# A change to a kernel

A Trainium2 kernel in raw Bass. Each change is traced through the code before it is run; then its result is given, and at the end why.

## The inputs

From the reference program:

~~~python
D_MODEL = 1024
BATCH = 1
SEQ = 1024
DEPTH = 2
GRID_W = 64
CTX_LEN = 256
HEAD_DIM = 64
ATT_WIDTH = D_MODEL // 2
ATT_HEADS = ATT_WIDTH // HEAD_DIM
LRU_WIDTH = D_MODEL // 2
LRU_BLOCKS = 8
LRU_BLOCK = LRU_WIDTH // LRU_BLOCKS
LRU_CONV = 4
LRU_PAD = (2, 1)
LRU_C = 8.0
IN_WIDTH_EVEN = 3 * ATT_WIDTH + 2 * LRU_WIDTH
WIN_ROWS_MAX = 8
WIN_COLS = 16
Q_ROWS = 2
SC_WIDTH = D_MODEL
SC_CONV = 3
SC_PAD = (1, 1)
FFN_HIDDEN = ((8 * D_MODEL + 3 * 256 - 1) // (3 * 256)) * 256
N_EVEN = (DEPTH + 1) // 2
N_ODD = DEPTH // 2
EPS = 1e-6
kernel_name = "hybrid_na_rglru_shortconv_dit"
_drawn_inputs = setup_inputs
def setup_inputs(seed: int = 0) -> dict:
    key = jax.random.key(seed)
    ks = iter(jax.random.split(key, 32))
    D = D_MODEL
    f32 = jnp.float32
    def nrm(shape, s):
        return s * jax.random.normal(next(ks), shape, f32)
    u = jax.random.uniform(next(ks), (N_EVEN, 2, LRU_WIDTH), f32, minval=0.9, maxval=0.999)
    p = u ** (1.0 / LRU_C)
    lam = jnp.log(p) - jnp.log1p(-p)
    return {
        "x": nrm((BATCH, SEQ, D), 1.0),
        "c": nrm((BATCH, D), 1.0),
        "ctx": nrm((BATCH, CTX_LEN, D), 1.0),
        "c_ctx": nrm((D,), 1.0),
        "mod_w": nrm((DEPTH, D, 6 * D), D ** -0.5),
        "mod_b": nrm((DEPTH, 6 * D), 0.02),
        "norm1_g": 1.0 + nrm((DEPTH, D), 0.05),
        "norm2_g": 1.0 + nrm((DEPTH, D), 0.05),
        "ffn_w_gu": nrm((DEPTH, D, 2 * FFN_HIDDEN), D ** -0.5),
        "ffn_w_down": nrm((DEPTH, FFN_HIDDEN, D), FFN_HIDDEN ** -0.5),
        "e_w_in": nrm((N_EVEN, D, IN_WIDTH_EVEN), D ** -0.5),
        "e_w_out": nrm((N_EVEN, ATT_WIDTH + LRU_WIDTH, D), (ATT_WIDTH + LRU_WIDTH) ** -0.5),
        "e_conv_w": nrm((N_EVEN, LRU_CONV, LRU_WIDTH), LRU_CONV ** -0.5),
        "e_conv_b": nrm((N_EVEN, LRU_WIDTH), 0.02),
        "e_lru_wr": nrm((N_EVEN, 2, LRU_BLOCKS, LRU_BLOCK, LRU_BLOCK), LRU_BLOCK ** -0.5),
        "e_lru_br": nrm((N_EVEN, 2, LRU_WIDTH), 0.02),
        "e_lru_wi": nrm((N_EVEN, 2, LRU_BLOCKS, LRU_BLOCK, LRU_BLOCK), LRU_BLOCK ** -0.5),
        "e_lru_bi": nrm((N_EVEN, 2, LRU_WIDTH), 0.02),
        "e_lru_lam": lam,
        "e_rpb": nrm((N_EVEN, ATT_HEADS, 2 * WIN_ROWS_MAX - 1, 2 * WIN_COLS - 1), 0.1),
        "o_w_in": nrm((N_ODD, D, 3 * SC_WIDTH), D ** -0.5),
        "o_conv_w": nrm((N_ODD, SC_CONV, SC_WIDTH), SC_CONV ** -0.5),
        "o_w_out": nrm((N_ODD, SC_WIDTH, D), SC_WIDTH ** -0.5),
        "final_g": 1.0 + nrm((D,), 0.05),
    }
def setup_inputs(seed=0):
    import zlib
    import numpy as np
    out = dict(_drawn_inputs(seed))
    spreads = {}
    factors = {'norm2_g': 2.744, 'e_lru_br': 8.0, 'e_lru_bi': 8.0, 'e_rpb': 8.0}
    for name, (base, spread) in spreads.items():
        noise = np.random.default_rng([zlib.crc32(name.encode()), seed]).standard_normal(out[name].shape)
        drawn = base * np.exp(spread * noise) if base else spread * noise
        out[name] = jnp.asarray(drawn.astype(out[name].dtype))
    for name, factor in factors.items():
        out[name] = (out[name] * factor).astype(out[name].dtype)
    return out
~~~

## The kernel

This version passes the check below. Parts that the changes do not touch are left out, as marked.

~~~python
from contextlib import ExitStack
import concourse.bass as bass
from concourse import mybir
ALU = mybir.AluOpType
ACT = mybir.ActivationFunctionType
AX_X = mybir.AxisListType.X
F32 = mybir.dt.float32
F32R = mybir.dt.float32r
P = 128
EPS = 1e-6
FAR = 1e30
GRID = 64
HALF = 512
# ... lines 14 to 16 left out
        self.eng, self.sem, self.n, self.base = eng, sem, 0, 0
    def run(self, ins):
        ins.then_inc(self.sem, 1)
        self.n += 1
        self.eng.wait_ge(self.sem, self.base + self.n)
    def begin_loop(self, i, per):
        self.start, self.base, self.per = self.n, i * per, per
    def end_loop(self, rounds):
        assert self.n - self.start == self.per, (self.n - self.start, self.per)
        self.n, self.base = self.start + rounds * self.per, 0
def backbone(nc, t):
    x, context, out = t["x"], t["ctx"], t["out"]
    _, SEQ, D = x.shape
    CTX = context.shape[1]
    FT = D // P
    TT = SEQ // P
    CT = CTX // P
    KEYS = CTX + SEQ
    LT = t["e_conv_b"].shape[1] // P
    HID = t["ffn_w_down"].shape[1]
    ROUNDS = HID // (2 * P)
    _, HEADS, NR, NC = t["e_rpb"].shape
# ... lines 39 to 42 left out
    with es:
        def sem(name):
            return es.enter_context(nc.semaphore(name))
        def keep(name, shape, dt=F32):
            return es.enter_context(nc.sbuf_tensor(name, shape, dt))
        def at(kb, name, shape, dt=F32):
            with ExitStack() as s:
                if kb:
                    s.enter_context(nc.sbuf_tensor("below_" + name, [P, int(kb * 256)], F32))
                return s.enter_context(nc.sbuf_tensor(name, shape, dt))
        h_spill = nc.dram_tensor("h_spill", (P, FT, SEQ), F32, kind="Internal").ap()
        q_spill = nc.dram_tensor("q_spill", (LT, P, SEQ), F32, kind="Internal").ap()
# ... lines 55 to 63 stand in the diff
        v_raw = at(25, "v_raw", [P, TT + CT, P])
        y_f = at(32, "y_f", [P, LT, SEQ])
        r_f = at(48, "r_f", [P, LT, SEQ])
        pt_hi0 = at(64, "pt_hi0", [P, 4, 7, P], F32R)
        pt_lo0 = at(78, "pt_lo0", [P, 4, 7, P], F32R)
        low_ctx = at(92, "low_ctx", [P, HEADS * TT])
        low_all = at(92.25, "low_all", [P, HEADS * TT])
        sums = at(92.5, "sums", [P, HEADS * TT])
        inv = at(92.75, "inv", [P, HEADS * TT])
        inv_rows = at(93, "inv_rows", [P, HALF])
        act_hi = keep("act_hi", [P, FT, SEQ], F32R)
        mod_ring = at(0, "mod_ring", [P, 4, UNIT])
        mod_row = at(16, "mod_row", [2, 2, UNIT])
        act_lo = keep("act_lo", [P, FT, SEQ], F32R)
# ... lines 78 to 80 left out
        ident = keep("ident", [P, P])
        ones = keep("ones", [P, P])
# ... lines 83 to 93 left out
        zero = keep("zero", [P, 1])
# ... lines 95 to 103 left out
        normed = at(60, "normed", [P, 2, HALF])
        x_in = at(32, "x_in", [P, TT + CT, D])
# ... lines 106 to 112 stand in the diff
        hid_f = at(84, "hid_f", [P, 2, HALF])
        mod_in_f = at(88, "mod_in_f", [P, 2, UNIT])
        mod_acc_f = at(60, "mod_acc_f", [P, UNIT])
        z_hi = at(64, "z_hi", [P, 2, SEQ], F32R)
        z_lo = at(72, "z_lo", [P, 2, SEQ], F32R)
# ... lines 118 to 123 left out
        lru_r = at(0, "lru_r", [P, 2, KEYS])
        lru_i = at(10, "lru_i", [P, 2, KEYS])
        lru_q = at(20, "lru_q", [P, 2, KEYS])
        gate_w = at(30, "gate_w", [P, 4, P])
        mod_in_p = at(32, "mod_in_p", [P, 2, UNIT])
        mod_acc_p = at(44, "mod_acc_p", [P, UNIT])
        g_gelu = at(40, "g_gelu", [P, SEQ])
        qk_out = at(48, "qk_out", [P, 5, HALF])
        v_tok = at(48, "v_tok", [P, TT + CT, LT * P])
        x_pad = at(68, "x_pad", [P, KEYS + 6])
        x_conv = at(73.5, "x_conv", [P, KEYS])
        ctx_hi = at(80, "ctx_hi", [P, FT, CTX], F32R)
# ... lines 136 to 141 stand in the diff
        k_hi = at(8, "k_hi", [P, 2, KEYS], F32R)
        k_lo = at(18, "k_lo", [P, 2, KEYS], F32R)
# ... lines 144 to 152 stand in the diff
        bank_f = bank[:, :, :].rearrange("p b n -> p (b n)")
        def w_slot(s):
            return (w_hi4[:, s, :], w_lo4[:, s, :]) if s < 4 else (w_hi2[:, s - 4, :], w_lo2[:, s - 4, :])
        U_P = 0
        U_V = U_P + 4 * LT
        U_O = U_V + 4
# ... lines 159 to 172 left out
        s_hi, s_split = sem("unit_hi"), sem("unit_split")
# ... lines 174 to 181 left out
        s_s, s_rs, s_lru = sem("decay_ready"), sem("root_ready"), sem("lru_done")
        s_rfree = sem("lru_result_free")
# ... lines 184 to 193 stand in the diff
        s_sc, s_min, s_exp = sem("scores_done"), sem("min_ready"), sem("probs_ready")
# ... lines 195 to 201 stand in the diff
        s_sg, s_cg, s_t = sem("short_done"), sem("cg_ready"), sem("t_ready")
        s_zf, s_zh, s_z = sem("z_ready"), sem("z_hi_ready"), sem("z_split")
# ... lines 204 to 219 left out
        SPREAD = (6, 5, 7) + (6,) * 8
        PAR = dict(n1=0, n2=16, nf=32, conv_w=40, conv_b=56, br=60, bi=68, lam=76, short_w=84, c=108)
        def window(b):
            lo = [min(max(r - 4, 0), SEQ // GRID - 8) for r in (2 * b, 2 * b + 1)]
            return lo[0] * GRID, lo[0] != lo[1]
        V_TILES = TT + CT
        V_ORDER = list(range(TT, V_TILES)) + list(range(TT))
        STEPS = TT * HEADS
        BLOCKS = STEPS // 4
        LABELS = 6
# ... lines 230 to 243 stand in the diff
        def width(s):
            return MID if window(s % TT)[1] else HALF
# ... lines 246 to 248 left out
        def used_o(j):
            return s_out, j + 1
# ... lines 251 to 260 left out
        def _(sp):
            w_in, w_out = t["e_w_in"][0], t["e_w_out"][0]
            AW = LT * P
            def load_unit(u, parity, src):
# ... lines 265 to 269 left out
                if len(src.shape) == 3:
                    dst = dst.rearrange("p (k m) -> p k m", k=src.shape[1])
# ... lines 272 to 275 left out
            for src in (t["norm1_g"].rearrange("l (r c) -> (l r) c", c=P),
# ... lines 277 to 286 left out
                sp.dma_start(par_rows[r:r + src.shape[0], :], src).then_inc(s_par, 16)
                r += src.shape[0]
            assert r == 124
            sp.dma_start(b_rows[:], t["mod_b"].rearrange("l (r c) -> (l r) c", c=P)).then_inc(s_par, 16)
# ... lines 291 to 300 stand in the diff
            for c in range(2):
# ... lines 302 to 304 left out
            def load_mod(ring, layer, which, n, k):
                sp.wait_ge(s_macc, 8 * n + (k + 1))
# ... lines 307 to 317 stand in the diff
                        for a in range(2):
                            sp.dma_start(gate_w[64 * a:64 * a + 64, 2 * d + g, 64 * a:64 * a + 64],
                                         w[0, d, bass.ds(2 * i + a, 1)].rearrange("a p n -> p (a n)")).then_inc(s_gw, 16)
# ... lines 321 to 335 left out
            for k in range(FT):
# ... lines 337 to 344 stand in the diff
                for a in range(2):
                    half = slice(64 * a, 64 * a + 64)
                    sp.dma_start(k_to[half, :], k_spill[pair, 64 * hh:64 * hh + 64, :]).then_inc(s_hraw, 16)
                    sp.dma_start(q_to[half, :], q_spill[pair, 64 * hh:64 * hh + 64, :]).then_inc(s_hraw, 16)
            def load_values(pair):
# ... lines 350 to 356 stand in the diff
            load_head(0)
            load_bias(0)
            sp.wait_ge(s_hd, 1)
            load_head(1)
# ... lines 361 to 367 stand in the diff
            for head in range(2, HEADS):
                if head % 2 == 0:
                    sp.wait_ge(s_vp, head // 2)
                    load_values(head // 2)
# ... lines 372 to 383 stand in the diff
            def ffn_loads(layer, u0, i, mod=None):
                gu, down = t["ffn_w_gu"][layer], t["ffn_w_down"][layer]
                for j, off in enumerate((0, HID, P, HID + P)):
# ... lines 387 to 411 left out
        def _(pool):
            steps = Steps(pool, s_bstep)
            steps.run(nc.gpsimd.memset(ident[:], 0.0))
            nc.gpsimd.affine_select(out=ident[:], in_=ident[:], compare_op=ALU.not_equal, fill=1.0, base=0,
                                    pattern=[[-1, P]], channel_multiplier=1).then_inc(s_ident, 1)
# ... lines 417 to 423 stand in the diff
                w_hi, w_lo = w_slot(slot)
                pool.wait_ge(s_raw[parity], 8 * u + (16 - 8 * parity))
                if free is not None:
                    pool.wait_ge(*free)
                nc.gpsimd.tensor_tensor(w_hi, raw[:, parity, :], ones[:, 0:1].to_broadcast([P, UNIT]),
                                        ALU.mult).then_inc(s_hi, 1)
                pool.wait_ge(s_hi, u + 1)
                nc.gpsimd.tensor_tensor(w_lo, raw[:, parity, :], w_hi, ALU.subtract).then_inc(s_split, 1)
# ... lines 432 to 443 left out
            for i in range(1, LT):
                for j in range(4):
                    split(4 * i + j, j, j % 2, used_p(i - 1, j))
                    if j == 1 and i >= 2:
                        store_lru(i - 2)
            for j in range(4):
                split(U_V + j, j, j % 2, used_p(LT - 1, j))
# ... lines 451 to 483 stand in the diff
                nc.gpsimd.tensor_tensor(q_st[64:P, slot, :], q_from[64:P, :], q_st[64:P, slot, :], ALU.subtract).then_inc(s_hd, 1)
                pool.wait_ge(s_hd, head + 1)
            def split_values(pair):
                slot = pair % 2
# ... lines 488 to 516 stand in the diff
                for j in range(6):
                    split(6 * i + (U_F0 + j), j, j % 2, used_f(0, i - 1, j))
            for j in range(8):
                split(U_S + j, j % 4, j % 2, used_f(0, ROUNDS - 1, j) if j < 4 else used_s(0, j - 4))
# ... lines 521 to 529 left out
        def _(pe):
            def product(dst, w, x_hi, x_lo, first, last):
                w_hi, w_lo = w
                pe.matmul(dst, w_hi, x_hi, start=first, stop=False)
                pe.matmul(dst, w_lo, x_hi, start=False, stop=False)
                return pe.matmul(dst, w_hi, x_lo, start=False, stop=last)
# ... lines 536 to 641 left out
            for n, tt in enumerate(V_ORDER):
# ... lines 643 to 645 left out
                for k in range(FT):
                    w_hi, w_lo = w_slot(k // 2)
                    sl = slice((k % 2) * HALF, (k % 2 + 1) * HALF)
                    mm = product(bank[:, n % 4, :], (a_hi[:, k, c0:c0 + P], a_lo[:, k, c0:c0 + P]),
                                 w_hi[:, sl], w_lo[:, sl], k == 0, k == FT - 1)
                mm.then_inc(s_v, 1)
            pe.wait_ge(s_gatev, 3 + 12 * LT)
            mod_totals(LT - 1, mod_acc_p)
            pe.wait_ge(s_vev, V_TILES)
            def scores(s):
                hd, b = divmod(s, TT)
# ... lines 657 to 720 stand in the diff
                pe.wait_ge(s_split, U_O + half * FT + m + 1)
                w_hi, w_lo = w_slot(slot)
                sl = slice(half * HALF, (half + 1) * HALF)
                for n in range(FT):
                    k = (n + LT) % FT
                    if half * FT + m == 0 and k == 0:
                        pe.wait_ge(s_yl, BLOCKS)
                    w = (w_hi[:, k * P:(k + 1) * P], w_lo[:, k * P:(k + 1) * P])
                    mm = product(dst, w, act_hi[:, k, sl], act_lo[:, k, sl], n == 0, n == FT - 1)
# ... lines 730 to 816 left out
        def _(act):
# ... lines 818 to 855 left out
            for tt in range(TT + CT):
                src = x[0, tt * P:(tt + 1) * P, :] if tt < TT else context[0, (tt - TT) * P:(tt - TT + 1) * P, :]
# ... lines 858 to 863 left out
            for tt in range(TT + CT):
                dst = h[:, 0:4, tt * P:(tt + 1) * P] if tt < TT else ctx_t[:, 0:4, (tt - TT) * P:(tt - TT + 1) * P]
                act.wait_ge(s_turn, 2 * tt + 1)
                nc.scalar.copy(dst, bank[:, 2 * (tt % 2), :].rearrange("p (f c) -> p f c", c=P)).then_inc(s_xpa, 1)
            act.wait_ge(s_xpa, TT + CT)
# ... lines 869 to 875 stand in the diff
                rms(n)
            for c in range(2):
                act.wait_ge(s_modmm, 4 + FT * (c + 1))
                for a in range(2):
                    nc.scalar.copy(mod_row[:, c, a * HALF:(a + 1) * HALF], bank[0:2, 2 * c + a, :]).then_inc(s_modrow, 1)
# ... lines 881 to 888 left out
            with act.Fori(0, LT) as i:
# ... lines 890 to 914 left out
                for g in range(12):
                    m, lo = g // 3, (g % 3) * HALF
# ... lines 917 to 927 left out
                for d in range(2):
                    sp = sp4[:, bass.ds(i + d * LT, 1)]
                    nc.scalar.activation(lru_r[:, d, :], lru_r[:, d, :], ACT.Exp, bias=sp, scale=sp).then_inc(s_s, 1)
# ... lines 931 to 933 left out
                    nc.scalar.activation(lru_q[:, d, :], lru_q[:, d, :], ACT.Sqrt).then_inc(s_rs, 1)
            act.wait_ge(s_qk, 16 + 80 * LT)
            for n, tt in enumerate(V_ORDER):
                act.wait_ge(s_v, n + 1)
                nc.scalar.copy(v_tok[:, tt, :], bank[:, n % 4, :]).then_inc(s_vev, 1)
                act.wait_ge(s_vev, n + 1)
                act.dma_start(v_spill[:, tt, :], v_tok[:, tt, :]).then_inc(s_vst, 16)
            def exps(s):
                w = width(s) + CTX
                act.wait_ge(s_min, s + 1)
                nc.scalar.activation(probs[s % 3][:, 0:w], probs[s % 3][:, 0:w], ACT.Exp, bias=low_all[:, s:s + 1], scale=-1.0,
# ... lines 945 to 959 stand in the diff
                if g:
                    act.wait_ge(s_yf, g)
                nc.scalar.copy(inv_rows[rows, :], bank[rows, 7, :]).then_inc(s_invr, 1)
# ... lines 963 to 977 stand in the diff
                q0 = 4 * ROUNDS * layer
# ... lines 979 to 1015 left out
        def _(dve):
# ... lines 1017 to 1059 left out
            def update(n0, idx, gate):
                half, m = divmod(idx, FT)
                dve.wait_ge(s_out, n0 + idx + 1)
                dst = h[:, m, half * HALF:(half + 1) * HALF]
                V.scalar_tensor_tensor(out=dst, in0=bank[:, 4 + m % 2, :], scalar=mods[:, gate, m:m + 1], in1=dst,
                                       op0=ALU.mult, op1=ALU.add).then_inc(s_hup, 1)
            def mod_unit(n, k, ring, acc):
# ... lines 1067 to 1070 left out
                else:
                    dve.wait_ge(s_macc, 8 * n + (k + 2))
                    ins = V.scalar_tensor_tensor(out=acc[:], in0=ring[:, k % 2, :], scalar=cond[:, k, 0:1], in1=acc[:],
# ... lines 1074 to 1153 left out
            def convolve(i):
                dve.wait_ge(s_projev, 10 * i + 10)
                for j in range(4):
                    w = par[:, bass.ds(i + (PAR["conv_w"] + j * LT), 1)]
                    for part, (src, dst, n) in enumerate(((0, 0, CTX), (CTX + 3, CTX, SEQ))):
# ... lines 1159 to 1161 left out
                        else:
                            ins = V.scalar_tensor_tensor(out=xc, in0=win, scalar=w, in1=xc, op0=ALU.mult, op1=ALU.add)
# ... lines 1164 to 1200 left out
            dve.wait_ge(s_v, V_TILES)
            def logits(s):
# ... lines 1203 to 1250 stand in the diff
                for q in range(4):
                    half, tile = divmod(q, 2)
                    dve.wait_ge(s_silu, 4 * i + (q0 + q + 1))
                    dve.wait_ge(s_gu, 8 * i + (2 * q0 + 2 * q + 2))
                    V.tensor_tensor(hid_f[:, q % 2, :], silu_g[:, q % 2, :], bank[:, 2 * tile + 1, :], ALU.mult).then_inc(s_hidf, 1)
                    dve.wait_ge(s_hidh, 4 * i + (q0 + q + 1))
                    sl = slice(half * HALF, (half + 1) * HALF)
# ... lines 1258 to 1342 left out
~~~

## The check

Each version is built for the chip and then run in the instruction-level simulator with its race detector on. The run must end, and the outputs must be finite and agree with the reference within bounds. A version can fail by a data race, a semaphore race, a deadlock, NaN or inf, wrong values, a read of memory that it has not written, or a refusal by the build. The simulator fills memory that was never written with NaN and refuses most reads of bytes that still belong to an earlier tile.

## Change 1, to the kernel above

~~~diff
--- before.py
+++ after.py
@@ -55,9 +55,6 @@
         k_spill = nc.dram_tensor("k_spill", (LT, P, KEYS), F32, kind="Internal").ap()
         v_spill = nc.dram_tensor("v_spill", (P, TT + CT, LT * P), F32, kind="Internal").ap()
         r_spill = nc.dram_tensor("r_spill", (LT, P, SEQ), F32, kind="Internal").ap()
-        PAD = 64
-        RPB = HEADS * NR * NC
-        rpb_pad = nc.dram_tensor("rpb_pad", (1, PAD + RPB + PAD), F32, kind="Internal").ap()
         rpb_wide = nc.dram_tensor("rpb_wide", (HEADS, NR, GRID, GRID), F32, kind="Internal").ap()
         k_raw = at(16, "k_raw", [P, KEYS])
         q_raw = at(21, "q_raw", [P, SEQ])
@@ -106,7 +103,8 @@
         ctx_t = at(72, "ctx_t", [P, FT, CTX])
         par_rows = at(80, "par_rows", [124, P])
         b_rows = at(80.5, "b_rows", [96, P])
-        zero_row = at(81, "zero_row", [1, PAD])
+        far_rows = at(96, "far_rows", [P, HEADS * NR * GRID * GRID // (4 * P)])
+        rpb_neg = at(99.75, "rpb_neg", [HEADS * NR, NC])
         hid_hi = at(64, "hid_hi", [P, 2, SEQ], F32R)
         hid_lo = at(72, "hid_lo", [P, 2, SEQ], F32R)
         silu_g = at(80, "silu_g", [P, 2, HALF])
@@ -136,6 +134,7 @@
         ctx_lo = at(88, "ctx_lo", [P, FT, CTX], F32R)
         EDGE = 14 * GRID
         MID = 10 * GRID
+        MID0 = EDGE + CTX
         WIDE = MID + CTX
         assert WIDE == 896 and WIDE <= UNIT
         q_st = at(0, "q_st", [P, 2, SEQ], F32R)
@@ -144,9 +143,8 @@
         probs = [at(28 + 3.5 * j, f"probs{j}", [P, WIDE]) for j in range(3)]
         pt_hi = [pt_hi0, at(38.5, "pt_hi1", [P, 4, 7, P], F32R)]
         pt_lo = [pt_lo0, at(52.5, "pt_lo1", [P, 4, 7, P], F32R)]
-        bias_t = at(68.5, "bias_t", [P, 2, EDGE + MID])
-        v_hi = at(80.5, "v_hi", [P, 2, TT + CT, P], F32R)
-        v_lo = at(90.5, "v_lo", [P, 2, TT + CT, P], F32R)
+        bias_t = at(66.5, "bias_t", [P, 2, MID0 + MID])
+        v_st = [at(80.5, "v_even", [P, 2, TT + CT, P], F32R), at(90.5, "v_odd", [P, 2, TT + CT, P], F32R)]
         k_raw0 = at(85.5, "k_raw0", [P, KEYS])
         q_raw0 = at(95.5, "q_raw0", [P, SEQ])
         bank = es.enter_context(nc.psum_tensor("bank", [P, 8, HALF], F32))
@@ -184,10 +182,10 @@
         s_rst, s_rin = sem("lru_stored"), sem("lru_reloaded")
         s_v, s_vev = sem("v_done"), sem("v_evacuated")
         s_ylh, s_yll = sem("lru_hi"), sem("lru_lo")
-        s_rpb, s_zero = sem("rpb_padded"), sem("zero_row_ready")
-        s_wide = sem("bias_widened")
-        s_braw = sem("bias_landed")
-        s_bias = sem("bias_built")
+        s_rpb, s_neg = sem("rpb_landed"), sem("rpb_negated")
+        s_far, s_filled, s_wide = sem("far_rows_ready"), sem("bias_filled"), sem("bias_widened")
+        s_bias = (sem("bias_landed0"), sem("bias_landed1"))
+        s_preset = sem("bias_preset")
         s_bstep = sem("pool_step")
         s_vst, s_vraw, s_vp = sem("v_stored"), sem("v_landed"), sem("v_split")
         s_hraw, s_hd, s_hstep = sem("qk_landed"), sem("qk_split"), sem("qk_hi")
@@ -195,7 +193,8 @@
         s_inv, s_spread, s_invr = sem("inverse_sums_ready"), sem("inverse_spread"), sem("inverse_rows_ready")
         s_pt = sem("probs_turned")
         s_pth, s_ptl = sem("turned_hi"), sem("turned_lo")
-        s_pv, s_yf, s_yh, s_yl = sem("pv_done"), sem("y_scaled"), sem("y_hi"), sem("y_lo")
+        s_pv, s_moved, s_fold = sem("pv_done"), sem("y_low_part_moved"), sem("y_folded")
+        s_yf, s_yh, s_yl = sem("y_scaled"), sem("y_hi"), sem("y_lo")
         s_out, s_hup = sem("out_done"), sem("h_updated")
         s_gu, s_silu, s_hidf = sem("gate_up_done"), sem("silu_ready"), sem("hidden_ready")
         s_hidh, s_hid = sem("hidden_hi"), sem("hidden_split")
@@ -230,14 +229,19 @@
         def slots(b):
             first, count = window(b)[0] // P, 4 + window(b)[1]
             labels = [c if b < 4 else TT - 1 - c for c in range(first, first + count)]
-            return {0 if n == LABELS - 1 else n: r for r, n in enumerate(labels)}
+            return {slot_of(n): r for r, n in enumerate(labels)}
+        def slot_of(n):
+            return {LABELS - 1: 0, LABELS - 2: 6}.get(n, n)
         def spans(half):
             out_ = []
             for n in (1, 2, 3, 0, 4, 5):
                 c = n if half == 0 else TT - 1 - n
                 at_ = [i for i in range(4) for f, wide in (window(4 * half + i),) if f // P <= c < f // P + 4 + wide]
-                out_.append((0 if n == LABELS - 1 else n, c, at_[0], at_[-1] + 1))
-            return out_[:3] + [(5 + x, TT + x, 0, 4) for x in range(CT)] + out_[3:]
+                out_.append((slot_of(n), c, at_[0], at_[-1] + 1))
+            return out_[:3] + [(4 + x, TT + x, 0, 4) for x in range(CT)] + out_[3:]
+        def parts_of(s):
+            k0, wide = window(s % TT)
+            return (CTX, 0) if wide else (0, HALF)
         def block_of(g):
             hd, half = divmod(g, 2)
             return slice(64 * (hd % 2), 64 * (hd % 2) + 64), hd // 2, slice(half * HALF, (half + 1) * HALF)
@@ -291,10 +295,11 @@
             order_p = (3 * AW, 0, AW, 4 * AW)
             for j in range(2):
                 load_unit(j, j, column_unit(w_in, order_p[j]))
-            sp.wait_ge(s_zero, 1)
-            sp.dma_start(rpb_pad[0:1, 0:PAD], zero_row[:]).then_inc(s_rpb, 16)
-            sp.dma_start(rpb_pad[0:1, PAD + RPB:], zero_row[:]).then_inc(s_rpb, 16)
-            sp.dma_start(rpb_pad[0:1, PAD:PAD + RPB], t["e_rpb"].rearrange("a h r c -> a (h r c)")).then_inc(s_rpb, 16)
+            sp.dma_start(rpb_neg[:], t["e_rpb"].rearrange("a h r c -> (a h r) c")).then_inc(s_rpb, 16)
+            sp.wait_ge(s_far, 1)
+            wide = rpb_wide.rearrange("h r c k -> (h r c k)").rearrange("(n p w) -> n p w", n=4, p=P)
+            for n in range(4):
+                sp.dma_start(wide[n], far_rows[:, :]).then_inc(s_filled, 16)
             for j in range(2, 4):
                 load_unit(j, j % 2, column_unit(w_in, order_p[j]))
             mod_w = t["mod_w"].rearrange("l (k p) (w n) -> l w k p n", p=P, n=UNIT)
@@ -307,11 +312,13 @@
                 if not isinstance(n, int):
                     alone(sp)
                 sp.dma_start(ring[:, k % 2, :], mod_w[layer, bass.ds(which, 1), k].rearrange("a p n -> p (a n)")).then_inc(s_mu[k % 2], 16)
-            for head in range(HEADS):
-                src = bass.AP(tensor=rpb_pad.tensor, offset=PAD + head * NR * NC + NC // 2, ap=[[NC, NR], [-1, GRID], [1, GRID]])
-                if head == 0:
-                    sp.wait_ge(s_rpb, 48)
-                sp.dma_start(rpb_wide[head], src).then_inc(s_wide, 16)
+            sp.wait_ge(s_filled, 64)
+            sp.wait_ge(s_neg, 1)
+            inner = bass.AP(tensor=rpb_wide.tensor, offset=8 * GRID, ap=[[GRID * GRID, HEADS * NR], [GRID + 1, GRID - 15], [1, 16]])
+            sp.dma_start(inner, rpb_neg[:, 7:23].rearrange("p (a k) -> p a k", a=1).to_broadcast([HEADS * NR, GRID - 15, 16])).then_inc(s_wide, 16)
+            for c in (*range(8), *range(GRID - 7, GRID)):
+                k = min(max(c - 8, 0), GRID - 16)
+                sp.dma_start(rpb_wide[:, :, c, k:k + 16].rearrange("h r k -> (h r) k"), rpb_neg[:, k - c + 15:k - c + 31]).then_inc(s_wide, 16)
             def load_gates(i):
                 for d in range(2):
                     for g, w in enumerate((t["e_lru_wr"], t["e_lru_wi"])):
@@ -337,8 +344,9 @@
                 load_mod_p(LT - 1, k)
             def load_bias(head):
                 for a in range(2):
-                    sp.dma_start(bias_t[64 * a:64 * a + 64, head % 2, 0:EDGE].rearrange("p (j c) -> p j c", c=GRID),
-                                 rpb_wide[head, 1 - a:15 - a].rearrange("j c k -> c j k")).then_inc(s_braw, 16)
+                    for lo, r, n in ((0, 1 - a, 14), (MID0 + a * GRID, 3, 8)):
+                        sp.dma_start(bias_t[64 * a:64 * a + 64, head % 2, lo:lo + n * GRID].rearrange("p (j c) -> p j c", c=GRID),
+                                     rpb_wide[head, r:r + n].rearrange("j c k -> c j k")).then_inc(s_bias[head % 2], 16)
             def load_head(head):
                 pair, hh = divmod(head, 2)
                 k_to, q_to = (k_raw0, q_raw0) if head < 2 else (k_raw, q_raw)
@@ -350,7 +358,7 @@
                 sp.dma_start(v_raw[:], v_spill[:, :, pair * P:(pair + 1) * P]).then_inc(s_vraw, 16)
             for j in range(2):
                 load_unit(U_O + j, j % 2, column_unit(w_out, j * P))
-            sp.wait_ge(s_wide, 16 * HEADS)
+            sp.wait_ge(s_wide, 16 * 16)
             sp.wait_ge(s_qk, 16 + 80 * LT)
             sp.wait_ge(s_rfree, 1 + LT)
             sp.wait_ge(s_v, CT)
@@ -361,7 +369,6 @@
             sp.wait_ge(s_vst, 16 * (TT + CT))
             sp.wait_ge(s_v, V_TILES)
             load_values(0)
-            sp.wait_ge(s_bias, 1)
             load_bias(1)
             for j in range(LT):
                 sp.dma_start(r_f[:, j, :], r_spill[j]).then_inc(s_rin, 16)
@@ -372,12 +379,11 @@
                 sp.wait_ge(s_hd, head)
                 load_head(head)
                 sp.wait_ge(s_min, 8 * (head - 1))
-                sp.wait_ge(s_bias, head)
                 load_bias(head)
             sp.wait_ge(s_sc, STEPS)
             sp.dma_start(h[:, 0:3, :], h_spill[:, 0:3, :]).then_inc(s_reload[0], 16)
             sp.dma_start(h[:, 3:6, :], h_spill[:, 3:6, :]).then_inc(s_reload[1], 16)
-            sp.wait_ge(s_pt, 2 * STEPS)
+            sp.wait_ge(s_pt, STEPS)
             sp.dma_start(h[:, 6:8, :], h_spill[:, 6:8, :]).then_inc(s_reload[2], 16)
             for j in range(2, 2 * FT):
                 load_unit(U_O + j, j % 2, column_unit(w_out, (j % FT) * P))
@@ -417,7 +423,9 @@
             nc.gpsimd.memset(zero[:], 0.0)
             nc.gpsimd.memset(eps_t[:], EPS).then_inc(s_ident, 1)
             nc.gpsimd.memset(ones[:], 1.0).then_inc(s_ident, 1)
-            nc.gpsimd.memset(zero_row[:], 0.0).then_inc(s_zero, 1)
+            nc.gpsimd.memset(far_rows[:], FAR).then_inc(s_far, 1)
+            pool.wait_ge(s_rpb, 16)
+            nc.gpsimd.tensor_scalar(rpb_neg[:], rpb_neg[:], -1.0, None, ALU.mult).then_inc(s_neg, 1)
             pool.sem_inc(s_rfree, 1)
             pool.wait_ge(s_ident, 3)
             def split(u, slot, parity, free=None):
@@ -451,33 +459,23 @@
                 if j == 1:
                     store_lru(LT - 2)
             store_lru(LT - 1)
-            def build_bias(head):
-                pool.wait_ge(s_braw, 32 * (head + 1))
-                edge = bias_t[:, head % 2, 0:EDGE].rearrange("p (j c) -> p j c", c=GRID)
-                mid = bias_t[:, head % 2, EDGE:EDGE + MID].rearrange("p (j c) -> p j c", c=GRID)
-                steps.run(nc.gpsimd.tensor_scalar(edge, edge, -1.0, None, ALU.mult))
-                for r in (0, 64):
-                    steps.run(nc.gpsimd.affine_select(
-                        out=edge[r:r + 64, :, 0:48], in_=edge[r:r + 64, :, 0:48], compare_op=ALU.is_ge,
-                        fill=FAR, base=8, pattern=[[0, 14], [1, 48]], channel_multiplier=-1))
-                    steps.run(nc.gpsimd.affine_select(
-                        out=edge[r:r + 64, :, 16:64], in_=edge[r:r + 64, :, 16:64], compare_op=ALU.is_ge,
-                        fill=FAR, base=7 - 16, pattern=[[0, 14], [-1, 48]], channel_multiplier=1))
-                steps.run(nc.gpsimd.tensor_copy(mid[:, 0:9, :], edge[:, 2:11, :]))
-                steps.run(nc.gpsimd.memset(mid[:, 9, :], FAR))
-                steps.run(nc.gpsimd.memset(mid[0:64, 8, :], FAR))
-                nc.gpsimd.memset(mid[64:P, 0, :], FAR).then_inc(s_bias, 1)
-                pool.wait_ge(s_bias, head + 1)
+            def preset_bias():
+                nc.gpsimd.memset(bias_t[:, :, EDGE:MID0], 0.0).then_inc(s_preset, 1)
+                nc.gpsimd.memset(bias_t[:, :, MID0 + 9 * GRID:MID0 + 10 * GRID], FAR).then_inc(s_preset, 1)
+                nc.gpsimd.memset(bias_t[0:64, :, MID0 + 8 * GRID:MID0 + 9 * GRID], FAR).then_inc(s_preset, 1)
+                nc.gpsimd.memset(bias_t[64:P, :, MID0:MID0 + GRID], FAR).then_inc(s_preset, 1)
             def high(dst, src, n):
                 return nc.gpsimd.tensor_tensor(dst, src, ones[:, 0:1].to_broadcast([P, n]), ALU.mult)
-            def split_head(head):
+            def split_head(head, part):
                 slot = head % 2
                 k_from, q_from = (k_raw0, q_raw0) if head < 2 else (k_raw, q_raw)
-                pool.wait_ge(s_hraw, 64 * (head + 1))
-                if head >= 2:
-                    pool.wait_ge(s_sc, 8 * (head - 1))
-                high(k_hi[:, slot, :], k_from[:], KEYS).then_inc(s_hstep, 1)
-                high(q_st[:, slot, :], q_from[:], SEQ).then_inc(s_hstep, 1)
+                if part == 0:
+                    pool.wait_ge(s_hraw, 64 * (head + 1))
+                    if head >= 2:
+                        pool.wait_ge(s_sc, 8 * (head - 1))
+                    high(k_hi[:, slot, :], k_from[:], KEYS).then_inc(s_hstep, 1)
+                    high(q_st[:, slot, :], q_from[:], SEQ).then_inc(s_hstep, 1)
+                    return
                 pool.wait_ge(s_hstep, 3 * head + 2)
                 nc.gpsimd.tensor_tensor(k_lo[:, slot, :], k_from[:], k_hi[:, slot, :], ALU.subtract).then_inc(s_hstep, 1)
                 pool.wait_ge(s_hstep, 3 * head + 3)
@@ -488,29 +486,59 @@
                 pool.wait_ge(s_vraw, 16 * (pair + 1))
                 if pair >= 2:
                     pool.wait_ge(s_pv, 4 * (pair - 1))
-                src, hi, lo = (a.rearrange("p t c -> p (t c)") for a in (v_raw[:, :, :], v_hi[:, slot], v_lo[:, slot]))
-                steps.run(high(hi, src, KEYS))
-                nc.gpsimd.tensor_tensor(lo, src, hi, ALU.subtract).then_inc(s_vp, 1)
-            split_head(0)
-            build_bias(0)
-            split_values(0)
-            split_head(1)
-            build_bias(1)
+                own = (slice(0, 64), slice(64, P))
+                for hh in range(2):
+                    steps.run(nc.gpsimd.tensor_tensor(v_st[hh][:, slot, :, own[hh]], v_raw[:, :, own[hh]],
+                                                      ones[:, 0:64].rearrange("p (a c) -> p a c", a=1).to_broadcast([P, V_TILES, 64]), ALU.mult))
+                for hh in range(2):
+                    nc.gpsimd.tensor_tensor(v_st[hh][:, slot, :, own[1 - hh]], v_raw[:, :, own[hh]],
+                                            v_st[hh][:, slot, :, own[hh]], ALU.subtract).then_inc(s_vp, 1)
+            def y_scaled(g):
+                pool.wait_ge(s_fold, g + 1)
+                pool.wait_ge(s_invr, g + 1)
+                y = y_f[block_of(g)]
+                nc.gpsimd.tensor_tensor(y, y, inv_rows[block_of(g)[0], :], ALU.mult).then_inc(s_yf, 1)
+            def y_low(g):
+                pool.wait_ge(s_yh, g + 1)
+                nc.gpsimd.tensor_tensor(act_lo[block_of(g)], y_f[block_of(g)], act_hi[block_of(g)], ALU.subtract).then_inc(s_yl, 1)
             def split_lru(j):
                 high(act_hi[:, LT + j, :], r_f[:, j, :], SEQ).then_inc(s_ylh, 1)
                 pool.wait_ge(s_ylh, j + 1)
                 nc.gpsimd.tensor_tensor(act_lo[:, LT + j, :], r_f[:, j, :], act_hi[:, LT + j, :], ALU.subtract).then_inc(s_yll, 1)
+            def out_weight(j):
+                free = (s_pv, BLOCKS - 1) if j < 3 else (s_yf, BLOCKS) if j == 3 else used_o(j - 4)
+                split(U_O + j, j % 4, j % 2, free)
+            preset_bias()
+            for part in range(2):
+                split_head(0, part)
+            for part in range(2):
+                split_head(1, part)
+            split_values(0)
             for head in range(2, HEADS):
+                y_scaled(2 * head - 4)
+                split_head(head, 0)
+                y_low(2 * head - 4)
+                split_head(head, 1)
+                y_scaled(2 * head - 3)
                 if head % 2 == 0:
                     split_values(head // 2)
-                split_head(head)
-                build_bias(head)
+                y_low(2 * head - 3)
             pool.wait_ge(s_rin, 16 * LT)
-            for j in range(LT):
-                split_lru(j)
-            for j in range(2 * FT):
-                free = (s_pv, BLOCKS - 1) if j < 3 else (s_yf, BLOCKS) if j == 3 else used_o(j - 4)
-                split(U_O + j, j % 4, j % 2, free)
+            y_scaled(BLOCKS - 4)
+            split_lru(0)
+            y_low(BLOCKS - 4)
+            split_lru(1)
+            y_scaled(BLOCKS - 3)
+            split_lru(2)
+            y_low(BLOCKS - 3)
+            split_lru(3)
+            y_scaled(BLOCKS - 2)
+            out_weight(0)
+            y_low(BLOCKS - 2)
+            y_scaled(BLOCKS - 1)
+            y_low(BLOCKS - 1)
+            for j in range(1, 2 * FT):
+                out_weight(j)
             for j in range(6):
                 split(U_F0 + j, j, j % 2, used_o(12 + j) if j < 4 else None)
             with pool.Fori(1, ROUNDS) as i:
@@ -657,64 +685,59 @@
                 k0, wide = window(b)
                 if b == 0:
                     pe.wait_ge(s_hd, hd + 1)
-                if s >= 2:
-                    pe.wait_ge(s_min, s - 1)
-                o = 2 * (s % 2) * HALF
+                if s:
+                    pe.wait_ge(s_min, s)
                 q = q_st[:, hd % 2, b * P:(b + 1) * P]
-                parts = [(0, CTX + k0, HALF), (width(s), 0, CTX)]
                 if wide:
-                    parts.insert(1, (HALF, CTX + k0 + HALF, MID - HALF))
+                    parts = [(0, 0, CTX), (CTX, CTX + k0, HALF - CTX), (HALF, HALF + k0, MID + CTX - HALF)]
+                else:
+                    parts = [(0, CTX + k0, HALF), (HALF, 0, CTX)]
                 for dst, src, n in parts:
-                    out_ = bank_f[:, o + dst:o + dst + n]
+                    out_ = bank_f[:, dst:dst + n]
                     pe.matmul(out_, q, k_hi[:, hd % 2, src:src + n], start=True, stop=False)
                     mm = pe.matmul(out_, q, k_lo[:, hd % 2, src:src + n], start=False, stop=True)
                 mm.then_inc(s_sc, 1)
             def turn_probs(s):
-                p, w, of = probs[s % 3], width(s), slots(s % TT)
+                p, of, (win, ctx0) = probs[s % 3], slots(s % TT), parts_of(s)
+                tiles = {4 + x: ctx0 + x * P for x in range(CT)}
+                tiles.update({n: win + of[n] * P for n in of})
                 pe.wait_ge(s_exp, s + 1)
-                if s:
-                    pe.wait_ge(s_ptl, 2 * s - 1)
-                for n in range(4):
-                    mm = pe.transpose(bank[:, 4, n * P:(n + 1) * P], p[:, of[n] * P:(of[n] + 1) * P], ident[:])
-                mm.then_inc(s_pt, 1)
-                if s:
-                    pe.wait_ge(s_ptl, 2 * s)
-                if 4 in of:
-                    pe.transpose(bank[:, 5, 0:P], p[:, of[4] * P:(of[4] + 1) * P], ident[:])
-                for x in range(CT):
-                    mm = pe.transpose(bank[:, 5, (x + 1) * P:(x + 2) * P], p[:, w + x * P:w + (x + 1) * P], ident[:])
+                if s >= 2:
+                    pe.wait_ge(s_ptl, s - 1)
+                for n in sorted(tiles):
+                    mm = pe.transpose(bank[:, 2 + 2 * (s % 2) + n // 4, n % 4 * P:(n % 4 + 1) * P], p[:, tiles[n]:tiles[n] + P], ident[:])
                 mm.then_inc(s_pt, 1)
             def inverse_spread(g):
                 pe.wait_ge(s_inv, g + 1)
                 if g:
                     pe.wait_ge(s_invr, g)
                 for j in range(4):
-                    mm = pe.matmul(bank[:, 7, j * P:(j + 1) * P], inv[:, 4 * g + j:4 * g + j + 1].to_broadcast([P, P]), ident[:],
-                                   start=True, stop=True)
+                    mm = pe.transpose(bank[:, 7, j * P:(j + 1) * P], inv[:, 4 * g + j:4 * g + j + 1].to_broadcast([P, P]), ident[:])
                 mm.then_inc(s_spread, 1)
             def values(g, part):
-                slot, buf, every = g // 4 % 2, g % 2, spans(g % 2)
+                hd, buf, every = g // 2, g % 2, spans(g % 2)
                 if part == 0:
-                    pe.wait_ge(s_ptl, 8 * g + 8)
+                    pe.wait_ge(s_ptl, 4 * g + 4)
                     if g % 4 == 0:
-                        pe.wait_ge(s_vp, g // 4 + 1)
+                        pe.wait_ge(s_vp, 2 * (g // 4 + 1))
                     if g:
-                        pe.wait_ge(s_yf, g)
+                        pe.wait_ge(s_fold, g)
                 for n in range(3 * part, min(3 * part + 3, len(every))):
                     to, tile, i0, i1 = every[n]
-                    mm = product(bank[:, 6, i0 * P:i1 * P], (v_hi[:, slot, tile, :], v_lo[:, slot, tile, :]),
-                                 pt_hi[buf][:, i0:i1, to, :], pt_lo[buf][:, i0:i1, to, :], n == 0, n == len(every) - 1)
+                    w, out_ = v_st[hd % 2][:, hd // 2 % 2, tile, :], bank[:, 6, i0 * P:i1 * P]
+                    pe.matmul(out_, w, pt_hi[buf][:, i0:i1, to, :], start=n == 0, stop=False)
+                    mm = pe.matmul(out_, w, pt_lo[buf][:, i0:i1, to, :], start=False, stop=n == len(every) - 1)
                 if part == 2:
                     mm.then_inc(s_pv, 1)
-            for j in range(-3, STEPS + 4):
+            for j in range(-2, STEPS + 5):
                 if 0 <= j < STEPS:
                     turn_probs(j)
-                if j >= 4 and j % 4 == 0:
-                    inverse_spread(j // 4 - 1)
-                if j >= 5 and j % 4:
-                    values((j - 5) // 4, (j - 5) % 4)
-                if j + 3 < STEPS:
-                    scores(j + 3)
+                if j >= 5 and j % 4 == 1:
+                    inverse_spread((j - 5) // 4)
+                if j >= 6 and j % 4 != 1:
+                    values((j - 6) // 4, (j - 6) % 4)
+                if j + 2 < STEPS:
+                    scores(j + 2)
             pe.wait_ge(s_yll, LT)
             def project_out(half, m, dst):
                 slot = (half * FT + m) % 4
@@ -869,7 +892,6 @@
             act.wait_ge(s_xpd, TT + CT)
             act.wait_ge(s_const, 1)
             nc.scalar.activation(sp_t[:, 1, :], sp_t[:, 0, :], ACT.Exp, scale=-1.0).then_inc(s_act, 1)
-            act.wait_ge(s_rpb, 48)
             for n in (0, 1, 2):
                 for f in range(FT):
                     square(n, f)
@@ -945,15 +967,14 @@
                                      accum_out=sums[:, s:s + 1]).then_inc(s_exp, 1)
             def turned_high(s):
                 g, i = divmod(s, 4)
-                pt, lo = pt_hi[g % 2][:, i], 4 if window(s % TT)[1] else 5
+                n = 7 if window(s % TT)[1] else 6
                 if s == 4:
                     act.wait_ge(s_vst, 16 * (TT + CT))
                 if i == 0 and g >= 2:
                     act.wait_ge(s_pv, g - 1)
-                act.wait_ge(s_pt, 2 * s + 1)
-                nc.scalar.copy(pt[:, 0:4, :], bank[:, 4, :].rearrange("p (c n) -> p c n", n=P)).then_inc(s_pth, 1)
-                act.wait_ge(s_pt, 2 * s + 2)
-                nc.scalar.copy(pt[:, lo:7, :], bank[:, 5, (lo - 4) * P:3 * P].rearrange("p (c n) -> p c n", n=P)).then_inc(s_pth, 1)
+                act.wait_ge(s_pt, s + 1)
+                o = (2 + 2 * (s % 2)) * HALF
+                nc.scalar.copy(pt_hi[g % 2][:, i, 0:n, :], bank_f[:, o:o + n * P].rearrange("p (c n) -> p c n", n=P)).then_inc(s_pth, 1)
             def inverse_rows(g):
                 rows = block_of(g)[0]
                 act.wait_ge(s_spread, g + 1)
@@ -963,15 +984,20 @@
             def y_high(g):
                 act.wait_ge(s_yf, g + 1)
                 nc.scalar.copy(act_hi[block_of(g)], y_f[block_of(g)]).then_inc(s_yh, 1)
-            for j in range(-1, STEPS + 6):
+            def low_part_moved(g):
+                act.wait_ge(s_pv, g + 1)
+                nc.scalar.copy(y_f[block_of(g)], bank[block_of(g + 2)[0], 6, :]).then_inc(s_moved, 1)
+            for j in range(-1, STEPS + 8):
+                if j >= 9 and j % 4 == 1 and j < STEPS + 8:
+                    low_part_moved((j - 9) // 4)
                 if j + 1 < STEPS:
                     exps(j + 1)
                 if 0 <= j < STEPS:
                     turned_high(j)
-                if 5 <= j < STEPS + 4 and j % 4 == 1:
-                    inverse_rows((j - 5) // 4)
-                if j >= 9 and j % 4 == 1:
-                    y_high((j - 9) // 4)
+                if j >= 6 and j % 4 == 2 and j < STEPS + 6:
+                    inverse_rows((j - 6) // 4)
+                if j >= 11 and j % 4 == 3:
+                    y_high((j - 11) // 4)
             act.wait_ge(s_const, 4)
             norm_pair(N_F0, 0)
             def ffn_round(layer, i):
@@ -1203,48 +1229,48 @@
                 hd, b = divmod(s, TT)
                 k0, wide = window(b)
                 w = width(s)
-                o = 2 * (s % 2) * HALF
+                if s >= 3:
+                    dve.wait_ge(s_pt, s - 2)
+                if s == 0:
+                    dve.wait_ge(s_preset, 4)
+                if b == 0:
+                    dve.wait_ge(s_bias[hd % 2], 64 * (hd // 2 + 1))
+                dve.wait_ge(s_sc, s + 1)
                 at0 = EDGE if wide else (k0 - 2 * b * GRID) + 6 * GRID
-                if s >= 3:
-                    dve.wait_ge(s_pt, 2 * (s - 3) + 2)
-                if b == 0:
-                    dve.wait_ge(s_bias, hd + 1)
-                dve.wait_ge(s_sc, s + 1)
-                steps.run(V.tensor_tensor_reduce(out=probs[s % 3][:, w:w + CTX], in0=bank_f[:, o + w:o + w + CTX],
-                                                 in1=zero[:, 0:1].to_broadcast([P, CTX]), scale=1.0, scalar=FAR, op0=ALU.add,
-                                                 op1=ALU.min, accum_out=low_ctx[:, s:s + 1]))
-                V.tensor_tensor_reduce(out=probs[s % 3][:, 0:w], in0=bank_f[:, o:o + w], in1=bias_t[:, hd % 2, at0:at0 + w],
-                                       scale=1.0, scalar=low_ctx[:, s:s + 1], op0=ALU.add, op1=ALU.min,
+                far = FAR
+                if wide or at0 + HALF == EDGE:
+                    w += CTX
+                else:
+                    far = low_ctx[:, s:s + 1]
+                    steps.run(V.tensor_tensor_reduce(out=probs[s % 3][:, w:w + CTX], in0=bank_f[:, w:w + CTX],
+                                                     in1=zero[:, 0:1].to_broadcast([P, CTX]), scale=1.0, scalar=FAR, op0=ALU.add,
+                                                     op1=ALU.min, accum_out=far))
+                V.tensor_tensor_reduce(out=probs[s % 3][:, 0:w], in0=bank_f[:, 0:w], in1=bias_t[:, hd % 2, at0:at0 + w],
+                                       scale=1.0, scalar=far, op0=ALU.add, op1=ALU.min,
                                        accum_out=low_all[:, s:s + 1]).then_inc(s_min, 1)
             def inverse_sums(g):
                 dve.wait_ge(s_exp, 4 * g + 4)
                 V.reciprocal(inv[:, 4 * g:4 * g + 4], sums[:, 4 * g:4 * g + 4]).then_inc(s_inv, 1)
             def turned_low(s):
                 g, i = divmod(s, 4)
-                lo = 4 if window(s % TT)[1] else 5
-                for n, (part, src) in enumerate(((slice(0, 4), bank[:, 4, :]), (slice(lo, 7), bank[:, 5, (lo - 4) * P:3 * P]))):
-                    dve.wait_ge(s_pth, 2 * s + n + 1)
-                    V.tensor_tensor(pt_lo[g % 2][:, i, part, :], src.rearrange("p (c n) -> p c n", n=P),
-                                    pt_hi[g % 2][:, i, part, :], ALU.subtract).then_inc(s_ptl, 1)
-            def y_scaled(g):
-                rows, pair, sl = block_of(g)
-                dve.wait_ge(s_pv, g + 1)
-                dve.wait_ge(s_invr, g + 1)
-                V.tensor_tensor(y_f[rows, pair, sl], bank[rows, 6, :], inv_rows[rows, :], ALU.mult).then_inc(s_yf, 1)
-            def y_low(g):
-                dve.wait_ge(s_yh, g + 1)
-                V.tensor_tensor(act_lo[block_of(g)], y_f[block_of(g)], act_hi[block_of(g)], ALU.subtract).then_inc(s_yl, 1)
-            for j in range(-2, STEPS + 7):
+                n = 7 if window(s % TT)[1] else 6
+                o = (2 + 2 * (s % 2)) * HALF
+                dve.wait_ge(s_pth, s + 1)
+                V.tensor_tensor(pt_lo[g % 2][:, i, 0:n, :], bank_f[:, o:o + n * P].rearrange("p (c n) -> p c n", n=P),
+                                pt_hi[g % 2][:, i, 0:n, :], ALU.subtract).then_inc(s_ptl, 1)
+            def y_folded(g):
+                y = y_f[block_of(g)]
+                dve.wait_ge(s_moved, g + 1)
+                V.tensor_tensor(y, bank[block_of(g)[0], 6, :], y, ALU.add).then_inc(s_fold, 1)
+            for j in range(-2, STEPS + 6):
                 if j + 2 < STEPS:
                     logits(j + 2)
-                if j >= 8 and j % 4 == 0:
-                    y_scaled(j // 4 - 2)
+                if j >= 9 and j % 4 == 1:
+                    y_folded((j - 9) // 4)
                 if 0 <= j < STEPS:
                     turned_low(j)
-                if j >= 3 and j % 4 == 3 and j < STEPS:
-                    inverse_sums(j // 4)
-                if j >= 10 and j % 4 == 2:
-                    y_low(j // 4 - 2)
+                if j >= 4 and j % 4 == 0 and j <= STEPS:
+                    inverse_sums(j // 4 - 1)
             last_updates(0, G1, N_F0)
             def hidden(layer, i, mod=None):
                 q0 = 4 * ROUNDS * layer
~~~

### Trace

1. The diff, hunk by hunk.
 - Declarations: `rpb_pad` and `zero_row` go. `far_rows` (at 96) and `rpb_neg` (at 99.75) are new, as is `MID0`. `bias_t` moves from 68.5 to 66.5 and grows. `v_hi/v_lo` become `v_st`.
 - Semaphores: `s_neg`, `s_far`, `s_filled`, `s_preset`, `s_moved`, `s_fold` are new, and `s_bias` becomes a pair. `s_braw` and `s_zero` go.
 - Helpers: `slot_of`, `spans`, `parts_of`.
 - SP: `rpb_wide` is filled with FAR, then windows are overwritten; `load_bias` makes four DMAs; the `s_bias` waits go; the `s_pt` wait is halved.
 - Pool: `preset_bias`, two-part `split_head`, new `split_values`, `y_scaled` and `y_low` moved here.
 - PE: scores in banks 0-1, turned probabilities in banks 2-5, two matmuls per value tile.
 - ACT: one `turned_high` copy, `low_part_moved`, shifted loop; the `s_rpb` wait goes.
 - DVE: merged logits, one `turned_low`, `y_folded`.

2. Sizes. `far_rows` is 8·15·4096/512 = 960 floats = 3.75 KiB, so 96..99.75. `rpb_neg` is 124 bytes per partition, ending below 100. `v_odd` ends at 100.5, where `v_lo` ended, so the top does not grow. `bias_t`: EDGE = 896, MID0 = 1152, MID = 640, so 2·1792·4 = 14336 bytes = 14 KiB, 66.5..80.5. `pt_lo1` is 52.5..66.5 and `v_even` starts at 80.5. These neighbours fit exactly.

3. Bias table. The `inner` DMA covers c = 8..56 (49 rows): start 8·64, step 65, 16 wide, ending at c = 56, k = 48..63, in bounds. Its source columns 7:23 equal k−c+15 for k = c−8. The remaining rows are 0..7 and 57..63, 15 DMAs, so 16 increments of 16, matching `sp.wait_ge(s_wide, 16 * 16)`. Row c = 0 reads 15:31 and c = 63 reads 0:16 of 31. The FAR fill is waited on with `s_filled` ≥ 64, the four DMAs' full count, before the overwrite; the negation by `s_neg`. This is written before read and ordered.

4. Logits and PSUM. A wide step needs 256 + 640 = 896 columns: 0..256 context, 256..512, 512..896; no matmul crosses a bank. Zeros at EDGE:MID0 sit over the context. At the edge case b = 0, at0 + 512 = 896 and the same zeros follow the window. `scores(s)` waits `s_min` ≥ s, so banks 0-1 are free of DVE reads. Turned banks alternate 2-3 and 4-5, with `s_ptl` ≥ s−1 before reuse at s. Bank 7 is reused after `s_invr`. These pairs are ordered.

5. Values and fold. Does the loop deadlock? `values(0,·)` comes at PE j = 6, 7, 8; `low_part_moved(0)` at ACT j = 9 before `exps(10)`; `y_folded(0)` at DVE j = 9 after `logits(11)`, whose scores PE issues at j = 9. `values(1,0)` at j = 10 waits `s_fold` ≥ 1, which needs nothing later than that. Bank 6 goes PE, ACT (`s_pv`), DVE (`s_moved`), PE (`s_fold`). The same shift by 4 holds in the middle; the last, g = 15, has parts at j = 66, 67, 68 and PE's range ends at 68. No cycle appears.

6. The moved `bias_t` start. Which other tensor occupies 66.5..68.5? `v_tok = at(48, "v_tok", [P, TT + CT, LT * P])` is 10·512·4 = 20 KiB, 48..68. Every declaration from `v_tok` to `bias_t` uses `at`, so they share one base. Tile 9 of `v_tok` is 66..68. The old `bias_t` at 68.5 was clear of it; the new one shares 66.5..68, columns 0..383 of slot 0.

7. Who writes there, and when? `load_bias(0)` writes slot 0 columns 0..895 from `rpb_wide`, covering 66.5..70. SP issues it after `sp.wait_ge(s_wide, ...)`, `s_qk` ≥ 16 + 80·LT, `s_rfree` ≥ 1 + LT and `sp.wait_ge(s_v, CT)`, then `load_head(0)`. The head DMAs are not waited on first. `s_v` ≥ 2 says only that PE has finished tiles 8 and 9, since `V_ORDER` starts 8, 9.

8. What does ACT do with tile 9? At n = 1 it runs `act.wait_ge(s_v, n + 1)`, that is `s_v` ≥ 2, then `nc.scalar.copy(v_tok[:, 9, :], bank[:, 1, :])`, then waits `s_vev` and starts the DMA to `v_spill` with `s_vst`. So the copy is released by the same value that releases SP. Neither the copy's `s_vev` nor the store's `s_vst` is waited on by SP before `load_bias(0)`.

9. Could another wait close it? `sp.wait_ge(s_vst, 16 * (TT + CT))` stands after `load_head(1)`, thus after `load_bias(0)`; it covers `load_bias(1)`, in slot 1 at 73.5..80.5, but not `load_bias(0)`. ACT's wait on `s_vst` at s = 4 protects `pt_hi1`/`pt_lo1`, not this. `s_rfree` and `s_qk` count earlier LRU and projection work. Both sides' waits are printed, and no path leads from tile 9's copy or store to the bias DMA. The Trainium skill's DMA page says completion semaphores are the ordering available between DMAs, so the store's read and the bias write are unordered too.

10. Remaining places. `preset_bias` touches slot 0 only from 70 upward and has no wait of its own; it follows `store_lru(LT - 1)`, whose waits are partly left out, so nothing rests on it. `out_weight(0)` waits `s_pv` ≥ 15, after g = 14's last read of `pt_hi0`. `y_low` writes through `act_lo` after `s_yh`.

11. Forecast. The arithmetic and the bank handoffs hold. The fault first met is the new overlap at 66.5..68: `load_bias(0)` against ACT's copy of `v_tok` tile 9 and against its store DMA, unordered on every schedule. The race detector should report it before wrong values are compared.

Verdict before the run: it fails with a data race (chance of passing: 4 in 100).

### Result

The version failed with a data race.

~~~text
RaceCondition: Single-core race (core 0)
WRITE(bias_t) without proper synchronization with prior op READ(ctx_hi) which is PE instruction #1185, but this WRITE is only synchronized with PE instructions through #1182.
Prior Instruction I-2678 :  PE Matmult out=[dt.float32@bank_set:[[4096, 128], [1, 512]]] in=[dt.float32r@w_lo4_set:[[4096, 128], [1, 512]], dt.float32r@ctx_hi_set:[[2048, 128], [1, 128]]] start_tensor_calc=False stop_tensor_calc=False tile_size=(128, 128) tile_position=(0, 0) 
Current Instruction I-973 :  PL Memset out=[dt.float32@bias_t_set+1728:[[3584, 128], [1792, 2], [1, 64]]] mode=Const constant=1900671690  update:S[bias_preset]++1
~~~

## Trying a fix

The Pool memset I-973, on columns from `MID0 + 9 * GRID` = 1728, is unordered behind PE's matmul I-2678 (#1185), which reads `ctx_hi`; the memset knows PE only through #1182. In slot 1 it starts at 66.5 + 3520/256 = 80.25 and ends at 80.5, inside `ctx_hi` (80..88). The change dropped `build_bias`'s wait for the bias DMAs, which stood behind `s_v`; `preset_bias` waits for nothing. It needs `s_v` ≥ `CT`, since tiles 8 and 9, first in `V_ORDER`, are the last `ctx_hi` readers. Two more slips need mending: `load_bias(0)` overlaps `v_tok` tile 9, as steps 6 to 9 hold, and needs the full `s_vst` count; `s_vp` now rises twice per pair, yet SP still waits for `head // 2` before refilling `v_raw`.

~~~diff
--- before.py
+++ after.py
@@ -364,9 +364,9 @@
             sp.wait_ge(s_v, CT)
             load_head(0)
-            load_bias(0)
             sp.wait_ge(s_hd, 1)
             load_head(1)
             sp.wait_ge(s_vst, 16 * (TT + CT))
             sp.wait_ge(s_v, V_TILES)
+            load_bias(0)
             load_values(0)
             load_bias(1)
@@ -375,5 +375,5 @@
             for head in range(2, HEADS):
                 if head % 2 == 0:
-                    sp.wait_ge(s_vp, head // 2)
+                    sp.wait_ge(s_vp, head)
                     load_values(head // 2)
                 sp.wait_ge(s_hd, head)
@@ -461,4 +461,5 @@
             store_lru(LT - 1)
             def preset_bias():
+                pool.wait_ge(s_v, CT)
                 nc.gpsimd.memset(bias_t[:, :, EDGE:MID0], 0.0).then_inc(s_preset, 1)
                 nc.gpsimd.memset(bias_t[:, :, MID0 + 9 * GRID:MID0 + 10 * GRID], FAR).then_inc(s_preset, 1)
~~~

The Pool wait places all four memsets behind the last context value tile. `load_bias(0)` then follows all ten `v_tok` stores, and each `v_raw` refill follows both subtractions of the previous pair. No new cycle appears: the value tiles need nothing that Pool issues after `preset_bias`, and `s_hd` ≥ 1 does not depend on the bias. The window layout, slot order and loop shifts recount correctly. What remains is an overlap or wait in a left-out line that this first message hid. Chance of passing: 80 in 100.

The patched version failed with a data race.

~~~text
RaceCondition: Serialization hazard (Pool instruction with Q7 core 4 writing SBUF partitions 64-79 then Pool instruction with Q7 core 0 writing SBUF partitions 64-79): the earlier instruction is Pool instruction #62 and engine Pool is only synchronized with Pool instructions through #59 when the current instruction issues; two Q7 cores both reading, or both writing, the same 16 SBUF partitions at the same time can corrupt data and hang the Pool engine (seen on trn2 hardware). Make the Pool engine wait for the earlier instruction's completion before it issues the current one.
Earlier instruction:
I-974 :  PL Memset out=[dt.float32@bias_t_set+1728:[[3584, 128], [1792, 2], [1, 64]]] mode=Const constant=1900671690  update:S[bias_preset]++1
Current instruction:
[cut]
~~~

### A second try, on top of the first

The first fault is gone; one that it hid now shows. Pool #62, the memset I-974, writes `MID0 + 9 * GRID` on all 128 partitions, so Q7 core 4 holds 64-79. The current instruction is cut, but core 0 on 64-79 fits the change's `nc.gpsimd.memset(bias_t[64:P, :, MID0:MID0 + GRID], FAR)`: cores count from the operand's start partition. Pool has waited only through #59. The memset needs `s_preset` ≥ 3 before it and ≥ 4 after. The change also moved `y_scaled` and `y_low` to Pool, where odd heads start at partition 64 among full-width `split_head`, `split_values`, `split_lru` and `out_weight` instructions with no wait between. Each of these helpers must end by waiting for its own last increment, which covers every order in which they are called.

~~~diff
--- before.py
+++ after.py
@@ -465,5 +465,7 @@
                 nc.gpsimd.memset(bias_t[:, :, MID0 + 9 * GRID:MID0 + 10 * GRID], FAR).then_inc(s_preset, 1)
                 nc.gpsimd.memset(bias_t[0:64, :, MID0 + 8 * GRID:MID0 + 9 * GRID], FAR).then_inc(s_preset, 1)
+                pool.wait_ge(s_preset, 3)
                 nc.gpsimd.memset(bias_t[64:P, :, MID0:MID0 + GRID], FAR).then_inc(s_preset, 1)
+                pool.wait_ge(s_preset, 4)
             def high(dst, src, n):
                 return nc.gpsimd.tensor_tensor(dst, src, ones[:, 0:1].to_broadcast([P, n]), ALU.mult)
@@ -477,4 +479,5 @@
                     high(k_hi[:, slot, :], k_from[:], KEYS).then_inc(s_hstep, 1)
                     high(q_st[:, slot, :], q_from[:], SEQ).then_inc(s_hstep, 1)
+                    pool.wait_ge(s_hstep, 3 * head + 2)
                     return
                 pool.wait_ge(s_hstep, 3 * head + 2)
@@ -495,4 +498,5 @@
                     nc.gpsimd.tensor_tensor(v_st[hh][:, slot, :, own[1 - hh]], v_raw[:, :, own[hh]],
                                             v_st[hh][:, slot, :, own[hh]], ALU.subtract).then_inc(s_vp, 1)
+                pool.wait_ge(s_vp, 2 * (pair + 1))
             def y_scaled(g):
                 pool.wait_ge(s_fold, g + 1)
@@ -500,14 +504,18 @@
                 y = y_f[block_of(g)]
                 nc.gpsimd.tensor_tensor(y, y, inv_rows[block_of(g)[0], :], ALU.mult).then_inc(s_yf, 1)
+                pool.wait_ge(s_yf, g + 1)
             def y_low(g):
                 pool.wait_ge(s_yh, g + 1)
                 nc.gpsimd.tensor_tensor(act_lo[block_of(g)], y_f[block_of(g)], act_hi[block_of(g)], ALU.subtract).then_inc(s_yl, 1)
+                pool.wait_ge(s_yl, g + 1)
             def split_lru(j):
                 high(act_hi[:, LT + j, :], r_f[:, j, :], SEQ).then_inc(s_ylh, 1)
                 pool.wait_ge(s_ylh, j + 1)
                 nc.gpsimd.tensor_tensor(act_lo[:, LT + j, :], r_f[:, j, :], act_hi[:, LT + j, :], ALU.subtract).then_inc(s_yll, 1)
+                pool.wait_ge(s_yll, j + 1)
             def out_weight(j):
                 free = (s_pv, BLOCKS - 1) if j < 3 else (s_yf, BLOCKS) if j == 3 else used_o(j - 4)
                 split(U_O + j, j % 4, j % 2, free)
+                pool.wait_ge(s_split, U_O + j + 1)
             preset_bias()
             for part in range(2):
~~~

Every Pool instruction that starts at partition 64 now has all earlier full-width ones complete before it, and is complete before the next. The added waits name only increments that Pool has already issued, so they bring no cycle; the counts are one per block, layer tile or unit, two per value pair, three per head. The `s_split` count matches PE's own `U_O` wait. A later overlap, hidden until now, is the main remaining risk. Chance of passing: 77 in 100.

The patched version passed the check.

The run confirms the patch as a whole in the simulator, not on a chip; the `load_bias(0)` and `s_vp` hunks were not tested alone. It cures the hazards but adds more order than needed. "with no wait between" is false: `split_head` already ended with `pool.wait_ge(s_hd, head + 1)`. "must end" is false for even heads, for `split_lru(0)` to `split_lru(2)` and for `out_weight(j)` past 0. No run reported a pair with `y_scaled` or `y_low`; those waits rest on reading the code. The first try's "in a left-out line" is false too: `preset_bias` is printed. Some Pool overlap and an early `load_bias(0)` are given up.

## Why change 1 failed

The message states the first rule: a write must be ordered behind the last read of the same bytes by another engine, here PE's. Before the change `build_bias(1)` wrote the same end of the region only after `pool.wait_ge(s_braw, 32 * (head + 1))`, fed by DMAs that SP issued after `s_v` ≥ V_TILES.

Its current instruction is cut, so that it is the memset on `bias_t[64:P, ...]` is inferred from core 0 on partitions 64-79. Before, `build_bias` ran each step but its last through `steps.run` and ended on a wait for `s_bias`, and `y_scaled` and `y_low` ran on DVE.

A chip can be harmed: the Trainium skill's overview says engines run in parallel unless a semaphore orders them, so 1e30 could reach V's product (not run).

The trace in hindsight. The outcome was reached by another pair than the one reported. Steps 6 to 9 name `load_bias(0)` against ACT's copy and store of `v_tok` tile 9. That overlap, 66.5..68, does follow from the printed lines, but no run reported it. The patched version orders it with the full `s_vst` count, so the results do not settle it.

Step 10 decided the miss: it saw that `preset_bias` "has no wait of its own" but placed only slot 0, and set it aside with "nothing rests on it" because the waits of `store_lru` are partly left out. It also did not ask which Q7 cores the memsets use.

Step 11 is false in "The fault first met is the new overlap at 66.5..68"; the message names a memset by Pool.

To carry over. When a fill moves from behind a waited load to an unguarded early memset, place every slot of the written slice in bytes and check which overlapping tensor is still being read or written by another engine or a DMA. On Pool, also check the start partitions of instructions that no wait separates.
